# A change to a kernel

A Trainium2 kernel in raw Bass. Each change is traced through the code before it is run; then its result is given, and at the end why.

## The inputs

From the reference program:

~~~python
D_MODEL = 1024
BATCH = 1
SEQ = 256
DEPTH = 2
HEAD_DIM = 64
CHUNK = 64
FOX_HEADS = 4
FOX_BLOCK = 128
GLA_HEADS = 4
GLA_LOWRANK = 16
GLA_TAU = 16.0
RET_HEADS = 4
ROPE_THETA = 10000.0
SSD_HEADS = 8
SSD_GROUPS = 2
SSD_STATE = 64
SSD_CONV = 4
SSD_INNER = SSD_HEADS * HEAD_DIM
SSD_CONV_CH = SSD_INNER + 2 * SSD_GROUPS * SSD_STATE
FOX_W = FOX_HEADS * HEAD_DIM
GLA_W = GLA_HEADS * HEAD_DIM
RET_W = RET_HEADS * HEAD_DIM
N_BRANCH = 4
FFN_HIDDEN = ((8 * D_MODEL + 3 * 256 - 1) // (3 * 256)) * 256
NORM_EPS = 1e-6
IN_SPLITS = (FOX_W, FOX_W, FOX_W, FOX_HEADS,
             GLA_W, GLA_W, GLA_W, GLA_LOWRANK, GLA_W,
             RET_W, RET_W, RET_W, RET_W,
             SSD_INNER, SSD_CONV_CH, SSD_HEADS,
             N_BRANCH * D_MODEL)
N_IN = sum(IN_SPLITS)
N_BRANCHES = 4
BRANCH_WIDTH = D_MODEL // N_BRANCHES
MOBA_HEADS = 4
MOBA_HEAD_DIM = BRANCH_WIDTH // MOBA_HEADS
MOBA_BLOCK = 256
MOBA_TOPK = 3
Q_BLOCK = 128
CONV_WIDTH = 3
DIFF_HEADS = 4
def setup_inputs(seed=0):
    out = dict(first_inputs(seed))
    for name, value in second_inputs(seed + 1).items():
        if name != "x":
            out[name + "_2"] = value
    return out
def setup_inputs(seed=0):
    import zlib
    import numpy as np
    out = dict(_drawn_inputs(seed))
    spreads = {}
    factors = {'fox_qn': 3.825,
     'fox_kn': 5.695,
     'gla_norm': 2.858,
     'ret_norm': 2.851,
     'ssd_conv_b': 3.059,
     'diff_lambda_2': 2.89,
     'ssd_norm': 2.985,
     'diff_subln_g_2': 3.668,
     'pool_scale_2': 2.999,
     'ffn_norm_g_2': 2.861}
    for name, (base, spread) in spreads.items():
        noise = np.random.default_rng([zlib.crc32(name.encode()), seed]).standard_normal(out[name].shape)
        drawn = base * np.exp(spread * noise) if base else spread * noise
        out[name] = jnp.asarray(drawn.astype(out[name].dtype))
    for name, factor in factors.items():
        out[name] = (out[name] * factor).astype(out[name].dtype)
    return out
~~~

## The kernel

This version passes the check below. Parts that the changes do not touch are left out, as marked.

~~~python
import math
from contextlib import ExitStack
import numpy as np
import concourse.bass as bass
from concourse import mybir
F32 = mybir.dt.float32
F32R = mybir.dt.float32r
I32 = mybir.dt.int32
U32 = mybir.dt.uint32
ALU = mybir.AluOpType
ACT = mybir.ActivationFunctionType
AX = mybir.AxisListType.X
P = 128
D = 1024
S = 256
KT = D // P
NT = S // P
# ... lines 18 to 25 left out
FB = 256
RAW = 6
HI = 3
# ... lines 29 to 55 left out
    at = 0
# ... lines 57 to 61 left out
    return np.eye(P, dtype=np.float32)
# ... lines 63 to 78 left out
def parameter_block(v):
# ... lines 80 to 88 left out
    half = lambda m: np.concatenate([twice(m), none(1)], 2)
# ... lines 90 to 99 left out
    at, out = 0, []
# ... lines 101 to 123 left out
def block_chunks(wa, wb, wd):
    J = wa.shape[1] // FB
    both = np.concatenate([wa.reshape(D, J, FB), wb.reshape(D, J, FB)], 2).reshape(D, J * 2 * FB)
# ... lines 127 to 177 left out
def program(nc, a, out, stop=99):
    ctx = ExitStack()
    with ctx:
# ... lines 181 to 185 left out
        top = [base + (-base) % 64]
        def sb(name, shape, dtype=F32, at=None):
            size = int(np.prod(shape[1:])) * 4
            if at is None:
                at = top[0]
                top[0] += size + (-size) % 32
                assert top[0] <= base + room, (name, top[0] - base, room)
            return nc.alloc_sbuf_tensor_at(name, shape, dtype, offset=at)
        ring_at = top[0]
# ... lines 195 to 202 stand in the diff
        g_at = top[0]
        gates = sb("gates", [P, NT, 4096])
        ghi = sb("ghi", [P, 2, NT, P], F32R, at=u_at)
        glo = sb("glo", [P, 2, NT, P], F32R, at=u_at + 2048)
        ghi2 = sb("ghi2", [P, 2, NT, P], F32R, at=u_at + 16384)
# ... lines 208 to 213 stand in the diff
        y = sb("y", [P, D], at=u_at + 11264)
        mhi = sb("mhi", [P, KT, S], F32R, at=u_at + 4096)
        mlo = sb("mlo", [P, KT, S], F32R, at=u_at + 16384 + 4096)
        hrow = sb("hrow", [P, NT, D], at=g_at)
        rope_t = sb("rope_t", [P, 3, NT, 8, 32], at=g_at + 8192)
        sq = sb("sq", [P, NT, 512], at=g_at + 16384)
        fgain = sb("fgain", [P, D], at=g_at + 16384)
        NC = max(v[0] + v[1] for v in CST.values())
        cst = sb("cst", [P, NC])
        def C(name, lo_=0, n=None):
            at, w = CST[name]
            return cst[:, at + lo_:at + (w if n is None else lo_ + n)]
        ident_t = sb("ident_t", [P, P])
# ... lines 227 to 236 left out
        nstat = sb("nstat", [P, 8])
        type1_at = top[0]
        nar_at = top[0]
        wsm = sb("wsm", [P, L1, KT, 28])
        wsm_lo = sb("wsm_lo", [P, L1, KT, 28], F32R, at=nar_at)
# ... lines 242 to 247 left out
        E = sb("E", [P, 6, 256])
# ... lines 249 to 269 left out
        top[0] = type1_at
# ... lines 271 to 284 left out
        top[0] = max(type1_end, type2_end)
        ybT = sb("ybT", [P, 2, S], at=u_at + 4 * 2560)
        plT = sb("plT", [P, 2, S], at=u_at + 4 * 2560 + 2048)
        yrows = [[sb(f"y{i}_{part}", [P, 2, S], F32R, at=at_ + 2048 * (part == "lo")) for part in ("hi", "lo")]
                 for i, at_ in ((1, u_at + 28672), (2, u_at + 12288), (3, kq2_at + 4096))]
# ... lines 290 to 328 left out
        if top[0] > base + room:
            raise ValueError("SBUF")
        bank = [ctx.enter_context(nc.psum_tensor(f"bank{i}", [P, 512], F32)) for i in range(8)]
        X = [4, 5, 6, 7]
# ... lines 333 to 336 left out
        def sem(name):
            return ctx.enter_context(nc.semaphore(name))
        full = [sem(f"bank_full{i}") for i in range(8)]
        free = [sem(f"bank_free{i}") for i in range(8)]
        raw_full = [sem(f"raw_full{i}") for i in range(RAW)]
        hi_ready = sem("hi_ready")
        lo_ready = sem("lo_ready")
        w_used = sem("w_used")
        half_done = sem("half_done")
        up_done = sem("branch_half_done")
        x_loaded, cst_loaded, par_loaded = sem("x_loaded"), sem("cst_loaded"), sem("par_loaded")
        narrow_rounded, narrow_split, glab_loaded = sem("narrow_rounded"), sem("narrow_split"), sem("glab_loaded")
        ident_loaded, bias_loaded = sem("ident_loaded"), sem("bias_loaded")
        par2_loaded, rows_out, bias_in, fgain_in, stored = (sem(n) for n in
            ("par2_loaded", "bias_rows_out", "bias_in", "final_gain_in", "stored"))
        narrow_loaded, tiles_set = sem("narrow_loaded"), sem("constant_tiles_set")
        tri_ready = sem("triangles_ready")
        strips_zeroed = sem("strips_zeroed")
        angles_ready, rot_ready, rates_ready = sem("angles_ready"), sem("rotary_ready"), sem("rates_ready")
        lam_summed, lam_exp = sem("lambda_sums"), sem("lambda_exp")
        first_in = [sem(f"first_weights_in{i}") for i in range(3)]
# ... lines 358 to 363 stand in the diff
        rows_gained = sem("rows_gained")
        pick_ready = sem("pick_ready")
        gather_hi = sem("gather_hi")
        normal_out, slots_zeroed, places_ready, slots_filled = (sem(n) for n in
            ("normal_rows_out", "slots_zeroed", "places_ready", "slots_filled"))
        pulsed = sem("pool_pulsed")
        rows_normal, root_ready = sem("rows_normal"), sem("final_root_ready")
        slot_in, xg_in, y_out, rows_back, x_summed = (sem(n) for n in
            ("slot_in", "gathered_rows_in", "expert_rows_out", "expert_rows_back", "x_summed"))
        moe_gain_in = sem("moe_gain_in")
        dve_link, act_link, pool_link = sem("vector_link"), sem("scalar_link"), sem("pool_link")
# ... lines 375 to 380 left out
        T = {name: sem(name) for name in STEPS}
        def at(name, l, n=1):
            return l * STEPS[name] + n
        uses, fulls = [0] * 8, [0] * 8
        USE, FULL, CH, FFB, HALF = {}, {}, {}, {}, {}
        UPS = {}
        def gbank(n, t, k=None):
            return 2 * ((n + (k is not None and k[0] == "mix2")) % 2) + t
# ... lines 389 to 396 left out
        def branch_of(j):
            n, kt = divmod(j, 10)
# ... lines 399 to 401 left out
        def claim(key, *banks, streamed=False):
            for b in banks:
                uses[b] += 1
                USE[key, b] = uses[b]
                if not streamed:
                    fulls[b] += 1
                    FULL[key, b] = fulls[b]
        phases = []
# ... lines 410 to 414 left out
        phases = phases[:2 * stop]
# ... lines 416 to 418 left out
        for k in phases:
# ... lines 420 to 425 left out
            if k[0] in ("mix1", "mix2"):
# ... lines 427 to 439 left out
                if k[0] == "mix1":
                    for i in range(1, ny):
                        claim((k, "yT", i), X[i % 4])
                    for n in range(2):
                        for br in range(4):
                            claim((k, "up", n, br), *up_banks(k, n, br), streamed=True)
# ... lines 446 to 448 left out
                for i in range(4):
                    claim((k, "mT", i), mbank(k, i))
                claim((k, "out"), 0, 1, 2, 3, streamed=True)
# ... lines 452 to 454 left out
            else:
                J = FFJ[k[0]]
                FFB[k] = ffb
                if k[0] == "moe":
                    claim((k, "logits"), X[0])
                    claim((k, "router"), X[0])
                    claim((k, "rank"), X[1])
                    claim((k, "gather"), 2, 3)
                    u0, f0 = list(uses), list(fulls)
                    for j in range(J):
                        claim((k, "U", j), j % 2, streamed=True)
                        if j == J - 1:
                            claim((k, "next"), 2, 3)
                        claim((k, "T", j), j % 2)
                    claim((k, "D"), X[0], X[1], streamed=True)
                    JU, JF = [m - n for m, n in zip(uses, u0)], [m - n for m, n in zip(fulls, f0)]
                    HALF[k, "last"] = len(HALF) + 1
                    claim((k, "turned"), X[2])
                    for b in (2, 3):
                        uses[b], fulls[b] = uses[b] - 1, fulls[b] - 1
                    claim((k, "scatter"), X[2], X[3], 2, 3)
# ... lines 476 to 484 stand in the diff
                    ffb += 2 * J
                    last_x = [(b, USE[(k, "D"), b] + 1) for b in X]
# ... lines 487 to 492 stand in the diff
            return USE[key, b]
        def ev(key, b):
            return USE[key, b] + 1
        def fl(key, b):
            return FULL[key, b]
        def ybank(k, i):
            return X[i % 4] if k[0] == "mix1" else X[2] if i in (0, 2) else X[3]
        def yrow(k, kt, part):
            if k[0] == "mix2" and kt > 1:
                return yrows[kt // 2 - 1][part][:, kt % 2, :]
            return (xhi, xlo)[part][:, 8 + kt if kt < 2 else kt - 2, :]
        def branch_sem(k, j):
            return (w_used, CH[k] + 32 + j // 4 + 1) if j % 4 == 3 else (up_done, UPS[k, j])
        def strips(a):
            return zs[:, a].rearrange("p t (j s) -> p t s j", s=32)
        def walk(eng, J, u0, tr, u1, dn, middle=None, late=lambda: None):
            u0(0, 0, 0)
            u1(0, 0, 1)
            u0(1, 0, 2)
            tr(0, 0)
            u1(1, 0, 3)
            dn(0, 0, 4)
            n = (J - 3) // 2
            def blocks(first, end):
                with eng.Fori(first, end) as it:
                    for j in (1, 2):
                        u0(j + 1, it, 2 + 3 * j)
                        tr(j, it)
                        u1(j + 1, it, 3 + 3 * j)
                        dn(j, it, 4 + 3 * j)
            if middle is None:
                blocks(0, n)
            else:
                blocks(0, n // 2)
                middle()
                blocks(n // 2, n)
            for j in range(1 + 2 * n, J - 1):
                u0(j + 1, 0, 2 + 3 * j)
                tr(j, 0)
                u1(j + 1, 0, 3 + 3 * j)
                dn(j, 0, 4 + 3 * j)
            late()
            tr(J - 1, 0)
            dn(J - 1, 0, 3 * J - 1)
        def job_walk(eng, J, first, last, u0, tr, u1, dn, behind, late, after=lambda j: None):
# ... lines 538 to 575 left out
        def _(sp):
# ... lines 577 to 582 left out
            def fetch(c, src, e=0, per=0):
                if c >= RAW:
                    sp.wait_ge(w_used, c - RAW + 1 + per * e)
                sp.dma_start(raw[:, c % RAW, :], src).then_inc(raw_full[c % RAW], 16)
# ... lines 587 to 618 left out
        def _(pe):
            mm = nc.tensor.matmul
            ident = ident_t[:, :]
            def tr(dst, src):
                return nc.tensor.transpose(dst, src, ident)
            def gemm_half(banks, c, k0, start, stop, it=0, middle=lambda: None):
                s, h = c % RAW, c % HI
                if c > 0:
                    pe.wait_ge(lo_ready, c + 1 + 6 * it)
                for k in range(4):
                    if c == 0 and k < 3:
                        pe.wait_ge(first_lo, k + 1)
                    elif c == 0:
                        pe.wait_ge(lo_ready, 1)
                    if k == 2:
                        middle()
                    for t in range(NT):
                        tok = slice(t * P, t * P + P)
                        wh, wl = (w[:, i, k * 512:k * 512 + 512] for w, i in ((hi, h), (lo, s)))
                        mm(bank[banks[t]][:, :], xhi[:, k0 + k, tok], wh, start=start and k == 0, stop=False)
                        mm(bank[banks[t]][:, :], xlo[:, k0 + k, tok], wh, start=False, stop=False)
                        last = mm(bank[banks[t]][:, :], xhi[:, k0 + k, tok], wl, start=False, stop=stop and k == 3)
                last.then_inc(w_used, 1)
            def gemm_rows(banks, c, lhs, first, final, it=0, by_half=False, by_columns=False, middle=lambda: None):
                s, h = c % RAW, c % HI
                pe.wait_ge(lo_ready, c + 1 + 6 * it)
                def part(k, t, n):
# ... lines 646 to 680 left out
            def norm(k, tiles):
# ... lines 682 to 689 left out
            def next_norm(k):
                if k in NEXT and NEXT[k][2] != "moe":
                    norm(NEXT[k], (0, 1))
            def rest_of_norm(k):
                key = ("norm", k[1], k[0])
                pe.wait_ge(free[X[1]], ev(key, X[1]))
                if READY[key] is not None:
                    norm(key, (2, 3))
# ... lines 698 to 866 left out
            def strip_scores(k, keys, width, r):
                def part(hs, cols, qs, ks, done):
# ... lines 869 to 951 left out
            def mixer(k):
# ... lines 953 to 958 left out
                def branch_pair(br):
# ... lines 960 to 966 left out
                    for n in range(2):
                        banks = up_banks(k, n, br)
                        for b in banks:
                            pe.wait_ge(free[b], use((k, "up", n, br), b))
# ... lines 971 to 978 left out
                        last.then_inc(up_done if n == 0 else w_used, 1)
                def merged_columns(half):
                    pe.wait_ge(T[name], at(name, l, 2 * half + 2))
                    for i in (2 * half, 2 * half + 1):
                        transposes_to((k, "mT", i), mbank(k, i), [u[:, t, (2 * i + j) * P:(2 * i + j + 1) * P] for j in range(2) for t in range(NT)])
                def branches():
                    c = c0 + 2 * nb
                    for j in range(4 * ny):
                        n, br, kt = branch_of(j)
                        banks, starts, ends = up_banks(k, n, br), j == 0 or branch_end(j - 1), branch_end(j)
                        s, h, o = (c + j // 4) % RAW, (c + j // 4) % HI, j % 4 * 512
                        if j % 4 == 0:
                            pe.wait_ge(lo_ready, c + j // 4 + 1)
                        if starts:
                            for b in banks:
                                pe.wait_ge(free[b], use((k, "up", n, br), b))
                        if n == 0 and kt % 2 == 0:
                            pe.wait_ge(free[ybank(k, kt // 2)], ev((k, "yT", kt // 2), ybank(k, kt // 2)))
# ... lines 997 to 1002 left out
                        if j % 4 == 3:
                            last.then_inc(w_used, 1)
                        elif ends:
                            last.then_inc(up_done, 1)
                        if ends and (n, br) == (1, 2):
                            merged_columns(0)
                pe.wait_ge(free[X[0]], ev(("norm", l, k[0]), X[0]))
                for pos in range(2 * nb):
                    n, half = divmod(pos, 2)
                    banks = [gbank(n, t, k) for t in range(NT)]
                    if half == 0:
                        for b in banks:
                            pe.wait_ge(free[b], use((k, "gemm", n), b))
                    gemm_half(banks, c0 + pos_step(k, pos), 4 * half, half == 0, half == 1,
                              middle=(lambda: rest_of_norm(k)) if pos == 0 else (lambda: merged_columns(0)) if not first and pos == 25 else lambda: None)
                    if pos == 0:
                        for i in (2, 3):
                            pe.wait_ge(free[X[i]], ev(("norm", l, k[0]), X[i]))
                        if k == phases[1]:
                            pe.wait_ge(cst_loaded, 16)
                    if pos == 1 and k == phases[1]:
                        b = X[3]
                        pe.wait_ge(bias_loaded, 16 * 3)
                        pe.wait_ge(free[b], use("bias_rows", b))
                        mm(bank[b][0:8, 0:384], tab[0:33, :], onehot[0:33, :], start=True, stop=True).then_inc(full[b], 1)
# ... lines 1028 to 1043 left out
                for b in range(4) if first else range(2):
                    pe.wait_ge(free[b], use((k, "out"), b))
                def other_columns():
                    for b in (2, 3):
                        pe.wait_ge(free[b], use((k, "out"), b))
                for i in range(4):
                    pe.wait_ge(free[mbank(k, i)], ev((k, "mT", i), mbank(k, i)))
                    gemm_rows((0, 1, 2, 3), c, lambda kk, t: (mhi[:, 2 * i + kk, t * P:t * P + P], mlo[:, 2 * i + kk, t * P:t * P + P]),
                              i == 0, i == 3, by_half=i == 3, by_columns=i == 0 and not first,
                              middle=(lambda: next_norm(k)) if i == 3 else (lambda: merged_columns(1)) if i == 1
                              else other_columns if i == 0 and not first else lambda: None)
                    c += 1
            def feed_forward(k, J):
                c0 = CH[k]
                def up(j, it, c, half):
# ... lines 1059 to 1090 stand in the diff
                for i in range(2):
                    b = 2 + i
                    pe.wait_ge(free[b], use((k, "gather"), b))
                    for m in range(4):
                        for t in range(NT):
                            last = mm(bank[b][:, m * P:m * P + P], hrow[:, t, (4 * i + m) * P:(4 * i + m + 1) * P],
                                      pick[:, t, :], start=t == 0, stop=t == NT - 1)
                    last.then_inc(full[b], 1)
            def scatter(k, J, nj):
                last = nj - 1
                def turned():
                    b = X[2]
                    pe.wait_ge(pick_ready, 2)
                    pe.wait_ge(free[b], use((k, "turned"), b))
                    for t in range(NT):
                        done = tr(bank[b][:, t * P:t * P + P], pick_g[:, t, :])
                    done.then_inc(full[b], 1)
                down_rows(k, J, J - 1, 0, 0, nj, between=turned, by_half=True)
                for b, (t, n) in zip((X[2], X[3], 2, 3), ((0, 0), (0, 1), (1, 0), (1, 1))):
                    pe.wait_ge(free[b], use((k, "scatter"), b) + JU[b] * last)
                    pe.wait_ge(free[X[n]], ev((k, "D"), X[n]) + JU[X[n]] * last)
                    mm(bank[b][:, :], pick_t[:, t, :], y[:, n * 512:n * 512 + 512], start=True, stop=True).then_inc(full[b], 1)
            def down_rows(k, J, j, it, o, e, job=None, between=lambda: None, by_half=False):
# ... lines 1114 to 1116 left out
                s, h = c % RAW, c % HI
                pe.wait_ge(lo_ready, c + 1 + 6 * it + 3 * J * e)
                def part(m, n):
                    dst, first, final = bank[X[n]][:, :], j == 0 and m == 0, j == J - 1 and m == 1
# ... lines 1121 to 1131 left out
                last.then_inc(w_used, 1)
            def expert_job(k, J, e, first, last):
                c0, per = CH[k] - 1, 3 * J
                def up(j, it, c, half):
                    b = j % 2
                    if half == 0:
                        pe.wait_ge(free[b], use((k, "U", j), b) + 2 * it + JU[b] * e)
                    if j == 0:
                        pe.wait_ge(free[2 + half], ev((k, "gather"), 2 + half) + JU[2 + half] * e)
                    s, h = (c0 + c) % RAW, (c0 + c) % HI
                    pe.wait_ge(lo_ready, c0 + c + 1 + 6 * it + per * e)
                    for m in range(4):
                        kt, w = 4 * half + m, slice(m * 512, m * 512 + 512)
                        mm(bank[b][:, :], xhi[:, kt, 0:P], hi[:, h, w], start=kt == 0, stop=False)
                        mm(bank[b][:, :], xlo[:, kt, 0:P], hi[:, h, w], start=False, stop=False)
                        last = mm(bank[b][:, :], xhi[:, kt, 0:P], lo[:, s, w], start=False, stop=kt == KT - 1)
                    last.then_inc(w_used, 1)
                def next_rows():
                    pe.wait_ge(xg_in, 16 * e + 16)
                    for i in range(2):
                        b = 2 + i
                        pe.wait_ge(free[b], use((k, "next"), b) + JU[b] * e)
                        for m in range(4):
                            last = tr(bank[b][:, m * P:m * P + P], xg[:, (4 * i + m) * P:(4 * i + m + 1) * P])
                        last.then_inc(full[b], 1)
                def turn(j, it):
                    b = j % 2
                    if last and j == J - 1:
                        return
                    turn_block(j, it)
                def turn_block(j, it):
                    b = j % 2
                    pe.wait_ge(free[b], use((k, "T", j), b) + 2 * it + JU[b] * e)
                    tr(bank[b][:, 0:P], gprod[:, 0, 0:P])
                    tr(bank[b][:, P:2 * P], gprod[:, 0, P:2 * P]).then_inc(full[b], 1)
                def down(j, it, c):
                    if j == 0:
                        for b in (X[0], X[1]):
                            pe.wait_ge(free[b], use((k, "D"), b) + JU[b] * e)
# ... lines 1171 to 1210 left out
        def _(act):
# ... lines 1212 to 1216 left out
            def go(dst, src, f, **kw):
                return nc.scalar.activation(dst, src, f, **kw)
            def conv(c, it=0, eo=0, per=0):
                if c >= END and not per:
                    return
                act.wait_ge(raw_full[c % RAW], 16 * (c // RAW + 1) + 16 * it + 16 * (per // RAW) * eo)
                if c >= HI:
                    act.wait_ge(w_used, c - HI + 1 + 6 * it + per * eo)
                go(hi[:, c % HI, :], raw[:, c % RAW, :], ACT.Copy).then_inc(hi_ready, 1)
# ... lines 1226 to 1236 left out
            def norm(k, n, ready):
# ... lines 1238 to 1246 left out
                def scale():
# ... lines 1248 to 1265 left out
                for i in range(4):
                    b = X[i]
                    act.wait_ge(full[b], fl(k, b))
                    for j in range(2):
                        kt = 2 * i + j
# ... lines 1271 to 1299 left out
            def gemm_out(k, n):
# ... lines 1301 to 1303 left out
                for t in range(NT):
# ... lines 1305 to 1307 left out
                    else:
                        o = (n - mixb) * 512
                        evac((k, "gemm", n), b, gates[:, t, o:o + 512], bank[b][:, :], ACT.Tanh,
                             scale=nstat[:, 6 + t:7 + t])
            def wait_full(key, b):
                act.wait_ge(full[b], fl(key, b))
# ... lines 1314 to 1418 left out
            def work2(k, pos):
# ... lines 1420 to 1422 left out
                if pos in (2, 10):
                    key = (k, "aqk" if pos == 2 else "dqk")
                    for i, scale in ((0, 1.0), (2, 0.125 if pos == 2 else 32 ** -0.5)):
                        b = X[1 if i == 0 else 0]
                        wait_full(key, b)
                        go(kq2[:, i].rearrange("p a b -> p (a b)"), bank[b][:, :], ACT.Copy, scale=scale).then_inc(T["kq2_hi"], 1)
# ... lines 1429 to 1453 left out
            def round_y(k, i):
# ... lines 1455 to 1461 left out
                for j in range(2):
                    kt = 2 * i + j
# ... lines 1464 to 1466 left out
            def round_merged(k, half):
                for i in (2 * half, 2 * half + 1):
                    b = mbank(k, i)
                    wait_full((k, "mT", i), b)
                    go(mhi[:, 2 * i:2 * i + 2, :], bank[b][:, :].rearrange("p (j t) -> p j t", j=2), ACT.Copy,
                       scale=0.5).then_inc(T["m_hi" if k[0] == "mix1" else "m_hi_b"], 1)
            def mixer(k):
# ... lines 1474 to 1476 left out
                for pos in range(2 * nb):
                    if pos > 0 or k == phases[1]:
                        conv(c0 + pos_step(k, pos) + 2)
# ... lines 1480 to 1482 left out
                    if k == phases[1] and pos == 10:
                        rotation()
                    if k == phases[1] and pos == 17:
# ... lines 1486 to 1490 left out
                    if not first and pos in UP_AT:
                        conv(c0 + up_step(UP_AT[pos]) + 2)
                c = c0 + 2 * nb
                if first:
                    for i in range(1, ny):
                        round_y(k, i)
                    for j in range(4 * ny):
                        if j % 4 == 0:
                            conv(c + j // 4 + 2)
                        if branch_end(j) and branch_of(j)[0:2] == (1, 2):
                            round_merged(k, 0)
                c += ny
                for i in range(4):
                    conv(c + i + 2)
                    if i == 1:
                        round_merged(k, 1)
            def feed_forward(k, J):
# ... lines 1508 to 1521 stand in the diff
                    b = 2 + i
                    act.wait_ge(full[b], fl((k, "gather"), b) + JF[b] * e)
                    go(xhi[:, 4 * i:4 * i + 4, 0:P], bank[b][:, :].rearrange("p (m n) -> p m n", m=4), ACT.Copy).then_inc(gather_hi, 1)
            def rows_done(k, J, o, e, by_half=False, halves=(0, 1)):
                for n in halves:
                    if by_half and n == 0:
                        act.wait_ge(half_done, HALF[k, "last"])
                    else:
                        act.wait_ge(w_used, CH[k] - 1 + o + 1 + 3 * J * e)
                    go(y[:, n * 512:n * 512 + 512], bank[X[n]][:, :], ACT.Copy).then_inc(free[X[n]], 1)
            def expert_job(k, J, e, first, last):
                c0, per = CH[k] - 1, 3 * J
                def down(j, it, c):
                    if not (last and j == J - 2):
                        conv(c0 + c + 2, it, e, per)
                def up_done(j, it, c):
                    conv(c0 + c + 2, it, e, per)
                    if j == 0 and not first:
                        rows_done(k, J, 1, e, halves=(0,))
                    act.wait_ge(w_used, c0 + c + 1 + 6 * it + per * e)
                    go(silu[:, 0, :], bank[j % 2][:, 0:FB], ACT.Silu).then_inc(silu_done, 1)
                def turn(j, it):
                    b = j % 2
                    act.wait_ge(full[b], fl((k, "T", j), b) + it + JF[b] * e)
                    go(ghi[:, :, j % 2, :], bank[b][:, 0:FB].rearrange("p (a b) -> p a b", a=2), ACT.Copy).then_inc(ghi_done, 1)
                    if j == 0 and not first:
                        rows_done(k, J, 1, e, halves=(1,))
                job_walk(act, J, first, last, lambda j, it, c: conv(c0 + c + 2, it, e, per), turn, up_done, down, lambda: None, lambda: gathered(k, e + 1))
# ... lines 1550 to 1558 left out
            act.dma_start(ident_t[:, :], a["ident"]).then_inc(ident_loaded, 16)
# ... lines 1560 to 1563 left out
            for k, ready in zip(phases, XREADY):
# ... lines 1565 to 1571 left out
                else:
                    def normalised(t):
                        act.wait_ge(rows_gained, t + 1)
                        go(hnorm[:, t, :], hrow[:, t, :], ACT.Copy, scale=nstat[:, 4 + t:5 + t]).then_inc(rows_normal, 1)
# ... lines 1576 to 1583 left out
                    for t in range(NT):
# ... lines 1585 to 1587 left out
                        go(nstat[:, 4 + t:5 + t], nstat[:, t:t + 1], ACT.Sqrt, scale=1.0 / D, bias=eps1).then_inc(root_ready, 1)
# ... lines 1589 to 1591 left out
        def _(dve):
# ... lines 1593 to 1598 left out
            def conv(c, it=0, eo=0, per=0):
                if c >= END and not per:
                    return
                dve.wait_ge(hi_ready, c + 1 + 6 * it + per * eo)
                V.tensor_tensor(lo[:, c % RAW, :], raw[:, c % RAW, :], hi[:, c % HI, :].bitcast(F32),
                                ALU.subtract).then_inc(lo_ready, 1)
            def conv_first(i):
# ... lines 1606 to 1610 left out
                V.tensor_tensor(lo[:, 0, w], raw[:, 0, w], hi[:, 0, w].bitcast(F32), ALU.subtract).then_inc(first_lo if i < 3 else lo_ready, 1)
            def lo_tiles(b, hi_sem, hi_val, i, gain, row=lambda kt, part: (xhi, xlo)[part][:, kt, :]):
                dve.wait_ge(hi_sem, hi_val)
                for j in range(2):
                    kt = 2 * i + j
# ... lines 1616 to 1620 left out
            def add_to_x(k, n):
                if k[0] in ("mix1", "mix2"):
                    banks, key, end = (0, 1, 2, 3), (k, "out"), CH[k] + (32 + 5 if k[0] == "mix1" else 26 + 4) + 4
                else:
                    banks, key, end = X, (k, "D"), CH[k] + 3 * FFJ[k[0]]
# ... lines 1626 to 1632 left out
            def norm(k, n, before=None):
# ... lines 1634 to 1674 left out
            def wait_full(key, b):
                dve.wait_ge(full[b], fl(key, b))
# ... lines 1677 to 1718 left out
            def convolve(k, i):
# ... lines 1720 to 1727 left out
                for sh in (1, 2, 3):
                    for j in range(2):
                        dst = E[:, 2 * i + j, sh:S]
# ... lines 1731 to 1742 left out
            def split_kq(k, key, n, i, b, scale=None):
                dve.wait_ge(T["kq_hi"], at("kq_hi", k[1], n))
                h, src = kq[:, i].rearrange("p a b -> p (a b)").bitcast(F32), bank[b][:, :]
                dst = kq[:, i + 1].rearrange("p a b -> p (a b)")
# ... lines 1747 to 1891 left out
            def work2(k, pos):
# ... lines 1893 to 1916 left out
                elif pos == 6:
# ... lines 1918 to 1923 left out
                    for sh in (1, 2):
                        for j in range(2):
                            dst = ybT[:, j, sh:S]
# ... lines 1927 to 1988 left out
            def mixer(k):
# ... lines 1990 to 1993 left out
                name, added = ("whole", "merged") if first else ("whole_b", "merged_b")
                def shares(n, br):
                    out_of(k, mixb + 2 * br + n)
                    for t in range(NT):
                        b = up_banks(k, n, br)[t]
                        gg = gates[:, t, br * 1024 + n * 512:br * 1024 + n * 512 + 512]
                        dst = u[:, t, n * 512:n * 512 + 512] if br == 0 else gg
                        V.scalar_tensor_tensor(out=dst, in0=gg, scalar=1.0, in1=bank[b][:, :], op0=ALU.add, op1=ALU.mult).then_inc(free[b], 1)
                def last_sums(n):
                    dve.wait_ge(T[added], at(added, l, 4 * n + 4 if first else 2 * n + 6))
                    for t in range(NT):
                        b = up_banks(k, n, 3)[t]
                        dve.wait_ge(free[b], ev((k, "up", n, 3), b))
                        m = u[:, t, n * 512:n * 512 + 512]
                        V.tensor_tensor(m, m, gates[:, t, 3072 + n * 512:3072 + n * 512 + 512], ALU.add).then_inc(T[name], 1)
                def split_merged(half):
                    for i in (2 * half, 2 * half + 1):
                        b, done = mbank(k, i), "m_hi" if first else "m_hi_b"
                        dve.wait_ge(T[done], at(done, l, i + 1))
                        V.scalar_tensor_tensor(out=mlo[:, 2 * i:2 * i + 2, :], in0=bank[b][:, :].rearrange("p (j t) -> p j t", j=2), scalar=0.5,
                                               in1=mhi[:, 2 * i:2 * i + 2, :].bitcast(F32), op0=ALU.mult, op1=ALU.subtract).then_inc(free[b], 1)
                for pos in range(2 * nb):
# ... lines 2016 to 2033 left out
                    if not first and pos in UP_AT:
                        br = UP_AT[pos]
                        conv(c0 + up_step(br) + 2)
                        dve.wait_ge(up_done, UPS[k, br])
# ... lines 2038 to 2040 left out
                        else:
                            dve.wait_ge(w_used, c0 + up_step(br) + 1)
                            shares(1, br)
                    if not first and pos == 25:
                        split_merged(0)
                        dve.wait_ge(w_used, c0 + up_step(3) + 1)
# ... lines 2047 to 2049 left out
                if first:
                    for i in range(1, ny):
                        split_y(k, i)
                    for j in range(4 * ny):
                        if j % 4 == 0:
                            conv(c0 + pos + j // 4 + 2)
# ... lines 2056 to 2063 left out
                for i in range(4):
                    if i < 3:
                        conv(c0 + pos + ny + i + 2)
                    if first and i == 0:
                        last_sums(1)
                    if i == 1:
                        split_merged(1)
            def feed_forward(k, J):
                c0, f0 = CH[k], FFB[k]
                def down(j, it, c):
# ... lines 2074 to 2093 stand in the diff
                last.then_inc(pick_ready, 1)
            def pick_last(k, e):
                b = X[2]
                for t in range(NT):
                    last = V.tensor_scalar(pick_g[:, t, :], C("slots"), jobpos[:, t, bass.ds(e, 1)], jobgate[:, t, bass.ds(e, 1)],
                                           ALU.is_equal, ALU.mult)
                last.then_inc(pick_ready, 1)
                wait_full((k, "turned"), b)
                V.tensor_copy(pick_t[:, :, :].rearrange("p t n -> p (t n)"), bank[b][:, 0:NT * P]).then_inc(free[b], 1)
            def gathered(k, e, halves=(0, 1)):
                for i in halves:
                    b, rows = 2 + i, slice(4 * i, 4 * i + 4)
                    dve.wait_ge(gather_hi, 2 * e + i + 1)
                    V.tensor_tensor(xlo[:, rows, 0:P], bank[b][:, :].rearrange("p (m n) -> p m n", m=4),
                                    xhi[:, rows, 0:P].bitcast(F32), ALU.subtract).then_inc(free[b], 1)
            def scattered(k, e):
                dve.wait_ge(x_summed, 4 * NT)
                for b, (t, n) in zip((X[2], X[3], 2, 3), ((0, 0), (0, 1), (1, 0), (1, 1))):
                    xx = x[:, t, n * 512:n * 512 + 512]
                    dve.wait_ge(full[b], fl((k, "scatter"), b) + JF[b] * e)
                    V.tensor_tensor(xx, bank[b][:, :], xx, ALU.add).then_inc(free[b], 1)
            def returned(p):
                t, i, n = p // 4, p // 2 % 2, slice(p % 2 * 512, p % 2 * 512 + 512)
# ... lines 2117 to 2121 left out
            def expert_job(k, J, e, first, last):
                c0, per, f0 = CH[k] - 1, 3 * J, FFB[k]
                def down(j, it, c):
# ... lines 2125 to 2134 left out
                def up_done(j, it, c):
# ... lines 2136 to 2142 left out
                    dve.wait_ge(silu_done, f0 + j + 1 + 2 * it + J * e)
                    V.tensor_tensor(gprod[:, 0, :], bank[j % 2][:, FB:2 * FB], silu[:, 0, :], ALU.mult).then_inc(free[j % 2], 1)
                    if last and j == J - 1:
                        V.tensor_tensor(*halves[1], ALU.subtract).then_inc(lo_ready, 1)
                def turn(j, it):
                    dve.wait_ge(ghi_done, f0 + j + 1 + 2 * it + J * e)
                    V.tensor_tensor(glo[:, :, j % 2, :], bank[j % 2][:, 0:FB].rearrange("p (a b) -> p a b", a=2),
                                    ghi[:, :, j % 2, :].bitcast(F32), ALU.subtract).then_inc(free[j % 2], 1)
                job_walk(dve, J, first, last, lambda j, it, c: conv(c0 + c + 2, it, e, per), turn, up_done, down,
                         lambda: return_tables() if first else None, lambda: gathered(k, e + 1), after)
            def route(k):
# ... lines 2154 to 2174 left out
                dve.wait_ge(norm_rstd, len([p for p in phases if p[0] == "norm"]))
                link(V.tensor_tensor(top2[:, :, 1:2], m8[:, :, 1:2], m8[:, :, 0:1], ALU.subtract))
                V.tensor_tensor(top2[:, :, 1:2], top2[:, :, 1:2], nstat[:, 4:6].unsqueeze(2), ALU.mult).then_inc(route_m, 1)
# ... lines 2178 to 2249 left out
            def angles():
# ... lines 2251 to 2255 left out
                A, Kt_, R = ang[:, 0], ang[:, 2], ang[:, 3]
# ... lines 2257 to 2271 left out
                    last = V.tensor_scalar(lam[:, l, 3:4], C("ones", 0, 1), LAM_INIT[l], None, ALU.mult)
# ... lines 2273 to 2443 left out
FFJ = {"ffn1": FH1 // FB, "ffn2": FH1 // FB, "moe": FH2 // FB}
# ... lines 2445 to 2477 left out
~~~

## The check

Each version is built for the chip and then run in the instruction-level simulator with its race detector on. The run must end, and the outputs must be finite and agree with the reference within bounds. A version can fail by a data race, a semaphore race, a deadlock, NaN or inf, wrong values, a read of memory that it has not written, or a refusal by the build. The simulator fills memory that was never written with NaN and refuses most reads of bytes that still belong to an earlier tile.

## Change 1, to the kernel above

~~~diff
--- before.py
+++ after.py
@@ -195,8 +195,8 @@
         raw = sb("raw", [P, RAW, 2048])
         lo = sb("w_lo", [P, RAW, 2048], F32R, at=ring_at)
         hi = sb("w_hi", [P, HI, 2048], F32R)
-        xhi = sb("xhi", [P, 10, S], F32R)
-        xlo = sb("xlo", [P, 10, S], F32R)
+        xboth = sb("xboth", [P, 2, 10, S], F32R)
+        xhi, xlo = xboth[:, 0, :, :], xboth[:, 1, :, :]
         x = sb("x", [P, NT, D])
         u_at = top[0]
         u = sb("u", [P, NT, 4096])
@@ -208,6 +208,9 @@
         glo2 = sb("glo2", [P, 2, NT, P], F32R, at=u_at + 16384 + 2048)
         silu = sb("silu", [P, NT, FB], at=u_at + 4096)
         gprod = sb("gprod", [P, NT, FB], at=u_at + 6144)
+        diag = sb("diag", [P, NT, P], at=u_at + 8192)
+        rstd_row = sb("rstd_row", [P, S], at=u_at + 9216)
+        side = sb("side", [P, 4, S], at=u_at + 10240)
         pick = sb("pick", [P, NT, P], at=u_at + 8192)
         pick_g = sb("pick_g", [P, NT, P], at=u_at + 9216)
         pick_t = sb("pick_t", [P, NT, P], at=u_at + 10240)
@@ -358,6 +361,9 @@
         first_hi, first_lo = sem("first_weights_hi"), sem("first_weights_lo")
         norm_rstd, norm_h, norm_hi = sem("norm_rstd"), sem("norm_rows"), sem("norm_hi")
         silu_done, ghi_done = sem("silu_done"), sem("gated_hi")
+        first_block_done, side_ready, gate_scaled, product_ready, glo_done = (sem(n) for n in
+            ("first_channels_done", "remainder_products_out", "gate_scaled", "gated_product_ready", "gated_lo"))
+        diag_ready = sem("rstd_diagonal_ready")
         route_m, route_e = sem("route_max"), sem("route_exp")
         chosen_ready, routed = sem("chosen_ready"), sem("routed")
         router_rounded, router_split = sem("router_rounded"), sem("router_split")
@@ -476,9 +482,8 @@
                     c += 2
                 else:
                     for j in range(J):
-                        for t in range(NT):
-                            claim((k, "U", j), 2 * (j % 2) + t, streamed=True)
-                            claim((k, "T", j), 2 * (j % 2) + t)
+                        claim((k, "U", j), 0, 1, 2, 3, streamed=True)
+                    claim((k, "R"), X[3])
                     claim((k, "D"), *X, streamed=True)
                     HALF[k, "D"] = len(HALF) + 1
                     c += 3 * J
@@ -487,6 +492,8 @@
         END = c
         READY = dict(zip(phases, XREADY))
         NEXT = dict(zip(phases, phases[1:]))
+        NORMS = {p: i for i, p in enumerate(p for p in phases if p[0] == "norm")}
+        DENSE = {p: i for i, p in enumerate(p for p in phases if p[0] in ("ffn1", "ffn2"))}
         def gated(j):
             return (ghi2, glo2) if j % 2 else (ghi, glo)
         def use(key, b):
@@ -1059,32 +1066,49 @@
                     if j == 0:
                         for i in (2, 3) if half else (0,):
                             pe.wait_ge(free[X[i]], ev(("norm", k[1], k[0]), X[i]))
-                    banks = [gbank(j, t) for t in range(NT)]
-                    if half == 0:
-                        for b in banks:
-                            pe.wait_ge(free[b], use((k, "U", j), b) + 2 * it)
-                    gemm_half(banks, c0 + c, 4 * half, half == 0, half == 1, it,
-                              middle=(lambda: rest_of_norm(k)) if j == 0 and half == 0 else lambda: None)
-                def turn(j, it):
-                    if j < J - 1:
-                        turn_block(j, it)
-                def turn_block(j, it):
-                    for t in range(NT):
-                        b = gbank(j, t)
-                        pe.wait_ge(free[b], use((k, "T", j), b) + 2 * it)
-                        tr(bank[b][:, 0:P], gprod[:, t, 0:P])
-                        tr(bank[b][:, P:2 * P], gprod[:, t, P:2 * P]).then_inc(full[b], 1)
+                    s, h = (c0 + c) % RAW, (c0 + c) % HI
+                    pe.wait_ge(lo_ready, c0 + c + 1 + 6 * it)
+                    def channels(m, kk):
+                        kt, w = 4 * half + kk, slice(kk * 512 + (m % 2) * FB + m // 2 * P, kk * 512 + (m % 2) * FB + m // 2 * P + P)
+                        both = bank[m][:, :].rearrange("p (a b) -> p a b", a=2)
+                        if kt < KT - 1:
+                            mm(both, hi[:, h, w], xboth[:, :, kt, :], start=kt == 0, stop=False)
+                            return mm(bank[m][:, 0:S], lo[:, s, w], xhi[:, kt, :], start=False, stop=False)
+                        mm(bank[m][:, 0:S], lo[:, s, w], xhi[:, kt, :], start=False, stop=False)
+                        return mm(both, hi[:, h, w], xboth[:, :, kt, :], start=False, stop=True)
+                    if j == 0 and half == 0:
+                        for m in range(4):
+                            pe.wait_ge(free[m], use((k, "U", j), m))
+                        for kk in range(4):
+                            if kk == 2:
+                                rest_of_norm(k)
+                            for m in range(4):
+                                last = channels(m, kk)
+                    else:
+                        for m in range(4):
+                            if half == 0:
+                                pe.wait_ge(free[m], use((k, "U", j), m) + 2 * it)
+                            for kk in range(4):
+                                last = channels(m, kk)
+                            if half == 1 and m == 1:
+                                last.then_inc(first_block_done, 1)
+                    last.then_inc(w_used, 1)
+                    if j == 0 and half == 1:
+                        b = X[3]
+                        pe.wait_ge(free[b], use((k, "R"), b))
+                        pe.wait_ge(diag_ready, DENSE[k] + 1)
+                        for t in range(NT):
+                            last = mm(bank[b][:, t * P:t * P + P], C("ones"), diag[:, t, :], start=True, stop=True)
+                        last.then_inc(full[b], 1)
                 def down(j, it, c):
                     if j == 0:
                         for b in X:
                             pe.wait_ge(free[b], use((k, "D"), b))
-                    for t in range(NT):
-                        b = gbank(j, t)
-                        pe.wait_ge(free[b], ev((k, "T", j), b) + 2 * it)
+                    pe.wait_ge(glo_done, FFB[k] + 2 * j + 2 + 4 * it)
                     gh, gl = gated(j)
                     gemm_rows(X, c0 + c, lambda kk, t: (gh[:, kk, t, :], gl[:, kk, t, :]), j == 0, j == J - 1, it, by_half=j == J - 1,
-                              middle=lambda: turn_block(J - 1, 0) if j == J - 2 else next_norm(k) if j == J - 1 else None)
-                walk(pe, J, lambda j, it, c: up(j, it, c, 0), turn, lambda j, it, c: up(j, it, c, 1), down)
+                              middle=(lambda: next_norm(k)) if j == J - 1 else lambda: None)
+                walk(pe, J, lambda j, it, c: up(j, it, c, 0), lambda j, it: None, lambda j, it, c: up(j, it, c, 1), down)
             def gather(k):
                 pe.wait_ge(rows_gained, NT)
                 pe.wait_ge(pick_ready, 1)
@@ -1508,14 +1532,26 @@
                 c0 = CH[k]
                 def up_done(j, it, c):
                     conv(c0 + c + 2, it)
-                    for t in range(NT):
-                        act.wait_ge(w_used, c0 + c + 1 + 6 * it)
-                        go(silu[:, t, :], bank[gbank(j, t)][:, 0:FB], ACT.Silu, scale=nstat[:, 4 + t:5 + t]).then_inc(silu_done, 1)
+                    for m in range(2):
+                        if m == 0:
+                            act.wait_ge(first_block_done, FFB[k] // 2 + j + 1 + 2 * it)
+                        else:
+                            act.wait_ge(w_used, c0 + c + 1 + 6 * it)
+                        for i in (2 * m, 2 * m + 1):
+                            last = go(side[:, i, :], bank[i][:, S:2 * S], ACT.Copy)
+                        last.then_inc(side_ready, 1)
+                    for m in range(2):
+                        act.wait_ge(gate_scaled, FFB[k] + 2 * j + m + 1 + 4 * it)
+                        go(silu[:, m, :], silu[:, m, :], ACT.Silu).then_inc(silu_done, 1)
+                    if j == J - 1:
+                        rounded(j, it)
+                def rounded(j, it):
+                    for m in range(2):
+                        act.wait_ge(product_ready, FFB[k] + 2 * j + m + 1 + 4 * it)
+                        go(gated(j)[0][:, m, :, :].rearrange("p t n -> p (t n)"), gprod[:, m, :], ACT.Copy).then_inc(ghi_done, 1)
                 def turn(j, it):
-                    for t in range(NT):
-                        b = gbank(j, t)
-                        act.wait_ge(full[b], fl((k, "T", j), b) + it)
-                        go(gated(j)[0][:, :, t, :], bank[b][:, 0:FB].rearrange("p (a b) -> p a b", a=2), ACT.Copy).then_inc(ghi_done, 1)
+                    if j < J - 1:
+                        rounded(j, it)
                 walk(act, J, lambda j, it, c: conv(c0 + c + 2, it) if c else None, turn, up_done, lambda j, it, c: conv(c0 + c + 2, it))
             def gathered(k, e):
                 for i in range(2):
@@ -2074,20 +2110,50 @@
                     if j < J - 1:
                         conv(c0 + c + 2, it)
                 def up_done(j, it, c):
+                    def added(m):
+                        if f0 + 2 * j + m > 1:
+                            dve.wait_ge(glo_done, f0 + 2 * j + m - 1 + 4 * it)
+                        dve.wait_ge(side_ready, f0 + 2 * j + m + 1 + 4 * it)
+                        for i, dst in ((2 * m, silu), (2 * m + 1, gprod)):
+                            V.tensor_tensor(dst[:, m, :], bank[i][:, 0:S], side[:, i, :], ALU.add).then_inc(free[i], 1)
+                    def scaled(m):
+                        for i, dst in ((2 * m + 1, gprod), (2 * m, silu)):
+                            dve.wait_ge(free[i], ev((k, "U", j), i) + 2 * it)
+                            last = V.tensor_tensor(dst[:, m, :], dst[:, m, :], rstd_row[:, :], ALU.mult)
+                        last.then_inc(gate_scaled, 1)
                     conv(c0 + c + 2, it)
-                    for t in range(NT):
-                        b = gbank(j, t)
-                        dve.wait_ge(silu_done, f0 + 2 * j + t + 1 + 4 * it)
-                        V.scalar_tensor_tensor(out=gprod[:, t, :], in0=bank[b][:, FB:2 * FB], scalar=nstat[:, 4 + t:5 + t],
-                                               in1=silu[:, t, :], op0=ALU.mult, op1=ALU.mult).then_inc(free[b], 1)
+                    added(0)
+                    if j > 0:
+                        scaled(0)
+                    added(1)
+                    if j == 0:
+                        b = X[3]
+                        wait_full((k, "R"), b)
+                        V.tensor_copy(rstd_row[:, :], bank[b][:, 0:S]).then_inc(free[b], 1)
+                        dve.wait_ge(free[b], ev((k, "R"), b))
+                        scaled(0)
+                    scaled(1)
+                    if j == J - 1:
+                        products(j, it)
+                def products(j, it):
+                    for m in range(2):
+                        dve.wait_ge(silu_done, f0 + 2 * j + m + 1 + 4 * it)
+                        V.tensor_tensor(gprod[:, m, :], gprod[:, m, :], silu[:, m, :], ALU.mult).then_inc(product_ready, 1)
+                    for m in range(2):
+                        dve.wait_ge(ghi_done, f0 + 2 * j + m + 1 + 4 * it)
+                        gh, gl = (part[:, m, :, :].rearrange("p t n -> p (t n)") for part in gated(j))
+                        V.tensor_tensor(gl, gprod[:, m, :], gh.bitcast(F32), ALU.subtract).then_inc(glo_done, 1)
                 def turn(j, it):
-                    for t in range(NT):
-                        b = gbank(j, t)
-                        dve.wait_ge(ghi_done, f0 + 2 * j + t + 1 + 4 * it)
-                        gh, gl = gated(j)
-                        V.tensor_tensor(gl[:, :, t, :], bank[b][:, 0:FB].rearrange("p (a b) -> p a b", a=2),
-                                        gh[:, :, t, :].bitcast(F32), ALU.subtract).then_inc(free[b], 1)
-                walk(dve, J, lambda j, it, c: conv(c0 + c + 2, it), turn, up_done, down)
+                    if j < J - 1:
+                        products(j, it)
+                def up_begun(j, it, c):
+                    conv(c0 + c + 2, it)
+                    if j == 0:
+                        dve.wait_ge(norm_rstd, NORMS["norm", k[1], k[0]] + 1)
+                        for t in range(NT):
+                            last = V.tensor_scalar(diag[:, t, :], ident_t[:, :], nstat[:, 4 + t:5 + t], None, ALU.mult)
+                        last.then_inc(diag_ready, 1)
+                walk(dve, J, up_begun, turn, up_done, down)
             def pick_first():
                 for t in range(NT):
                     last = V.tensor_scalar(pick[:, t, :], C("slots"), jobpos[:, t, 0:1], nstat[:, 4 + t:5 + t], ALU.is_equal, ALU.mult)
~~~

### Trace

1. The hunks in order.
- `xhi`, `xlo` become views of one tensor `xboth` [P, 2, 10, S].
- New overlays in `u`: `diag` at +8192, `rstd_row` at +9216, `side` at +10240.
- New semaphores: `first_block_done`, `side_ready`, `gate_scaled`, `product_ready`, `glo_done`, `diag_ready`.
- Dense claims: U on banks 0-3 per block, T dropped, R on X[3] = bank 7.
- `NORMS`, `DENSE` index tables.
- PE: the up matmul has weights stationary and `xboth` moving, transposes removed, a `ones` × `diag` matmul into bank 7, `down` waits `glo_done`.
- ACT: copies into `side`, in-place Silu, `rounded` writes `ghi`.
- DVE: `added`, `scaled`, `products`, and the `diag` build.

2. Space. `xboth` is 2·10·256·4 = 20480 bytes, equal to 2 × 10240. Offsets from `u_at`: ghi 0-2048, glo 2048-4096, silu 4096-6144, gprod 6144-8192, diag 8192-9216, rstd_row 9216-10240, side 10240-14336, ghi2/glo2 16384-20480. These are disjoint among the dense buffers. `side` overlaps `mhi`, `pick_t`, `y`, `ybT`, `plT` and a `yrows` pair, which belong to mixer and moe phases. Reading `xhi[:, kt, :]` from the view addresses the same layout as before.

3. Values. `block_chunks` puts wa in columns 0:256 and wb in 256:512 of each 512-wide row. `w` starts at kk·512 + (m%2)·256 + (m//2)·128: m=0 gate channels 0:128, m=1 up 0:128, m=2 gate 128:256, m=3 up 128:256. DVE `added(m)` sends bank 2m to `silu` and 2m+1 to `gprod`, which matches. Columns 0:256 hold whi·xhi + wlo·xhi, columns 256:512 hold whi·xlo; their sum is the three-term product of `gemm_half`. `rstd_row[m, t·128+n]` = Σ_k diag[k,t,n] = rstd of token n of tile t. `gprod[:, m, :]` is channel × token, and `gh[:, kk, t, :]` is read with kk = m. The layout agrees.

4. Accumulation and operands. The first write per bank is `mm(both, …, start=kt == 0)` over all 512 columns, so every bit is set before the 0:S matmul adds. Four groups sit in four banks. The R matmuls each use `start=True, stop=True` on disjoint columns; the Trainium skill, PSUM — Partial Sum Buffer, says a start clears bits and keeps data. Moving size is 2·256 = 512, float32r on both operands. The DVE add has one PSUM input. R is 128 columns of fp32 by fp32; the width of "ones" in `CST` is left out.

5. PE counts on banks 0-3. Let u0 = use(U,0). Block j has use u0+j, the loop adds 2·it: template j=2, it=1 gives u0+4, block 4. `free[i]` rises once per block in `added`. `lo_ready` and `w_used` counts are unchanged: one `w_used` per half. In half 1 `first_block_done` rides on the last m=1 matmul and `w_used` on m=3, different instructions. ACT waits FFB/2 + j + 1 + 2·it; with J=11, the first dense phase at FFB=0 waits 1…11. For later phases this needs FFB to count dense blocks only; the moe branch's `ffb` line is left out, and the final phase order is left out with it.

6. Bank 7. Claims: norm, R, D. PE waits `use(R)`, the norm's evacuation, already waited through `ev(norm, X[3])` at half 1. DVE `wait_full(R)`, copies, increments `free[7]`; `down(0)` waits `use(D)` = use(R)+1. `last_x` follows `USE[D]`. Closed.

7. PSUM sharing in banks 0-3. ACT reads bank[i][:, 256:512] after `first_block_done` (banks 0,1, while PE writes 2,3) or `w_used` (banks 2,3). DVE reads only after `side_ready`, so the two never overlap on a bank. PE rewrites after `free[i]`, which follows both. `side_ready` sits on the second copy only; both copies are on the ACT queue, which the same PSUM page calls strict FIFO.

8. Reuse of `side[:, i]`. ACT block j+1 writes after PE's block j+1, which waited `free[i]` from the DVE add that read it. Ordered.

9. Reuse of `silu[:, m]` and `gprod[:, m]`. Is the wait in `added` the right count? It is f0+2j+m−1: for j=1, m=0 it is f0+1, the `glo` write of block 0, m=0; j=1, m=1 gives f0+2; template j=2, it=1, m=0 gives f0+7, block 3, m=0 (2·3+1). That instruction followed `ghi_done`, `product_ready` and `silu_done`, so all earlier readers have completed. At f0=0, j=0 the values −1 and 0 are skipped by `> 1`.

10. Same-engine chains on DVE. `scaled` waits `free[i]` ≥ ev(U,j)+2·it before touching `dst`; `rstd_row` is covered by `free[7]` ≥ ev(R). `gate_scaled` is on the `silu` multiply, issued after the `gprod` multiply; `products` reaches `gprod` through ACT's `silu_done`. The `glo` subtract reads `gprod` after `ghi_done`, which follows `product_ready`. Increment order at j=0 is scaled(0), scaled(1), matching f0+1, f0+2.

11. Reuse of `ghi`/`glo` for block j against `down(j−2)`. PE order is dn(j−2), u0(j), u1(j); ACT's `w_used` wait for u1(j) precedes `rounded(j)`, and matmuls complete in order. `down(j)` waits f0+2j+2, both halves; each `glo_done` implies its `ghi_done`.

12. Deadlock, first trips. PE: u0(0), u1(0), R, u0(1), u1(1), dn(0). DVE: conv2, diag, conv3, added/scaled(0), conv4, products(0), conv5, added(1). ACT: conv3, side(0), silu(0), conv4, rounded(0), conv5, side(1). ACT conv4 needs `w_used` for chunk 1; PE u0(1) needs chunk 2 and `free`, given by added(0). conv5 needs chunk 2 used. conv7 needs dn(0), which needs `glo_done` 2, issued earlier. Last trips: at u1(J−1) ACT runs `rounded`, DVE `products`, with tr(J−2) earlier in the walk, so counts stay in order; dn(J−2) and dn(J−1) follow. No cycle.

13. `diag` and `nstat`. DVE waits `norm_rstd` ≥ NORMS+1; `route` waits the count of norm phases, consistent with one increment per norm. Earlier readers of those `u` bytes are PE transposes, which precede the `out` gemm and the norm. The next phase's writer of `nstat[:, 4:6]` needs bank X results that follow `glo_done`. The next dense `diag` write follows this phase's `wait_full(R)` on DVE. `diag_ready` sits on the t=1 write only. The norm's lines, and DVE's order against `ident_loaded`, are left out.

14. Removed waits. The T waits on `free[b]` go with the transposes; `full[0..3]` lose both claim and increment, so later `fl` values stay consistent. `silu_done` and `ghi_done` still rise 2 per block.

15. Weighing. No printed count disagrees and no cycle appears. The riskiest new access is DVE overwriting `silu`/`gprod` in `added`, closed by `dve.wait_ge(glo_done, f0 + 2 * j + m - 1 + 4 * it)`. Remaining risk lies in increments attached only to the last of two instructions and in the overlays' phase boundaries, whose lines are left out. The version is expected to pass.

Verdict before the run: it passes the check (chance of passing: 66 in 100).

### Result

The version passed the check. It also gave the right result on a Trainium2 chip.

## Why change 1 passed

A near version read memory that it had not written, or went out of bounds:

~~~text
RuntimeError: Attempt to read data for sbuf tensor xboth_54 (id: 12) accessed memory that's potentially conflicting with
  - xhi_52 (line 193, 
~~~

From that version to this one:

~~~diff
--- before.py
+++ after.py
@@ -196,8 +196,6 @@
         lo = sb("w_lo", [P, RAW, 2048], F32R, at=ring_at)
         hi = sb("w_hi", [P, HI, 2048], F32R)
-        x_at = top[0]
-        xhi = sb("xhi", [P, 10, S], F32R)
-        xlo = sb("xlo", [P, 10, S], F32R)
-        xboth = sb("xboth", [P, 2, 10, S], F32R, at=x_at)
+        xboth = sb("xboth", [P, 2, 10, S], F32R)
+        xhi, xlo = xboth[:, 0, :, :], xboth[:, 1, :, :]
         x = sb("x", [P, NT, D])
         u_at = top[0]
@@ -2114,4 +2112,6 @@
                 def up_done(j, it, c):
                     def added(m):
+                        if f0 + 2 * j + m > 1:
+                            dve.wait_ge(glo_done, f0 + 2 * j + m - 1 + 4 * it)
                         dve.wait_ge(side_ready, f0 + 2 * j + m + 1 + 4 * it)
                         for i, dst in ((2 * m, silu), (2 * m + 1, gprod)):
~~~

The most exposed new access is the PE operand in `mm(both, hi[:, h, w], xboth[:, :, kt, :], ...)`, which reads the high and low parts of row `kt` through one access pattern. The deciding rule is the check's own: the simulator refuses most reads of bytes that still belong to another tensor.

The near version allocated `xhi` and `xlo` as tensors and laid `xboth = sb("xboth", [P, 2, 10, S], F32R, at=x_at)` over them. The addresses agree: 10·256·4 = 10240 bytes each, 20480 together. But every writer stored under `xhi` or `xlo`, so `xboth` was read without having been written under its own name. The message names that pair, `xboth_54` against `xhi_52`; the reader is a matmul in `channels`, the only code that uses `xboth` there apart from its allocation.

The passing version closes this with `xhi, xlo = xboth[:, 0, :, :], xboth[:, 1, :, :]`. The writers now store into `xboth` itself, at unchanged addresses. The other differing lines, the `glo_done` wait in `added`, order DVE's writes to `silu` and `gprod` and do not touch the tensors of the message; what the near version would do without that wait is not shown.

Other overlays, such as `lo` over `raw` at `ring_at`, are written under their own name before they are read: DVE's `conv` writes `lo`, and PE waits `lo_ready`. `diag`, `rstd_row` and `side` are likewise written first, behind `diag_ready`, `free[b]` and `side_ready`. An aliased `xboth` on a chip is not run.

The trace in hindsight. Two statements are false, without harm to the verdict. Step 5 says that the moe branch's `ffb` line is left out; that branch is printed whole and has none, and `ffb += 2 * J` stands in the dense branch, so FFB counts dense blocks only. Step 13 says that the earlier readers of the `diag` bytes are PE transposes that precede the `out` gemm; `mhi` at `u_at + 4096` covers 4096-12288, so the `out` matmuls themselves read those bytes, and the order rests on the norm following the `out` gemm, in lines left out. Step 2 touched the deciding place, noting that the view "addresses the same layout as before" with 20480 = 2 × 10240, but did not ask under which name the bytes are written, which is what the near version broke. Step 15 ranked the `glo_done` wait as the riskiest access; its counts f0+1, f0+2 and f0+7 recount correctly. Steps 4, 5 and 13 rested on left-out lines: the width of "ones", the phase order, the norm. The pass settles these and the last-instruction increments for this check, and the chip run gave the right result for these inputs.

To carry over. When a change adds a combined operand over two SBUF tensors so that one instruction reads both, check that the writers store through views of that same tensor; most reads through a second allocation at the same offset that nothing has written under its own name are refused by the simulator as reads of bytes belonging to the earlier tensor.
